# A change to a kernel

A Trainium2 kernel in raw Bass. Each change is traced through the code before it is run; then its result is given, and at the end why.

## The inputs

From the reference program:

~~~python
D_MODEL = 1024
BATCH = 1
SEQ = 512
DEPTH = 1
CHUNK = 64
MEM_LEN = 256
HEAD_DIM = 64
SB_HEADS = 8
SB_WIDTH = SB_HEADS * HEAD_DIM
POOL_WINDOWS = (2, 4, 8, 16)
POOL_GROUPS = 4
POOL_GROUP_DIM = 64
POOL_WIDTH = POOL_GROUPS * POOL_GROUP_DIM
X_HEADS = 4
X_WIDTH = X_HEADS * HEAD_DIM
N_BRANCH = 3
IN_COLS = 3 * SB_WIDTH + POOL_WIDTH + X_WIDTH + N_BRANCH * D_MODEL
Q_BLOCK = 128
N_GROUPS = 4
EXPERTS_PER_GROUP = 4
N_EXPERTS = N_GROUPS * EXPERTS_PER_GROUP
TOP_K = 2
EXPERT_FF = 512
EPS = 1e-6
kernel_name = "stickbreak_pool_memxattn_hiermoe_trunk"
_drawn_inputs = setup_inputs
def setup_inputs(seed: int = 0) -> dict:
    key = jax.random.key(seed)
    ks = jax.random.split(key, 24)
    f = jnp.float32
    L, D = DEPTH, D_MODEL
    def nrm(k, shape, fan_in):
        return jax.random.normal(k, shape, f) * (fan_in ** -0.5)
    def gain(k, shape):
        return 1.0 + 0.02 * jax.random.normal(k, shape, f)
    return {
        "x": jax.random.normal(ks[0], (BATCH, SEQ, D), f),
        "mem": jax.random.normal(ks[1], (BATCH, MEM_LEN, D), f),
        "norm_mix": gain(ks[2], (L, D)),
        "norm_mem": gain(ks[3], (L, D)),
        "w_in": nrm(ks[4], (L, D, IN_COLS), D),
        "w_pool": nrm(ks[5], (L, POOL_GROUPS, POOL_GROUP_DIM, POOL_GROUP_DIM), POOL_GROUP_DIM),
        "pool_scale": gain(ks[6], (L, POOL_WIDTH)),
        "w_kv_mem": nrm(ks[7], (L, D, 2 * X_WIDTH), D),
        "w_up_sb": nrm(ks[8], (L, SB_WIDTH, D), SB_WIDTH),
        "w_up_pool": nrm(ks[9], (L, POOL_WIDTH, D), POOL_WIDTH),
        "w_up_x": nrm(ks[10], (L, X_WIDTH, D), X_WIDTH),
        "w_out": nrm(ks[11], (L, D, D), D),
        "norm_ffn": gain(ks[12], (L, D)),
        "w_group": nrm(ks[13], (L, D, N_GROUPS), D),
        "b_group": 0.01 * jax.random.normal(ks[14], (L, N_GROUPS), f),
        "w_router": nrm(ks[15], (L, D, N_EXPERTS), D),
        "b_router": 0.01 * jax.random.normal(ks[16], (L, N_EXPERTS), f),
        "w_gate": nrm(ks[17], (L, N_EXPERTS, D, EXPERT_FF), D),
        "w_up": nrm(ks[18], (L, N_EXPERTS, D, EXPERT_FF), D),
        "w_down": nrm(ks[19], (L, N_EXPERTS, EXPERT_FF, D), EXPERT_FF),
        "norm_final": gain(ks[20], (D,)),
    }
def setup_inputs(seed=0):
    import zlib
    import numpy as np
    out = dict(_drawn_inputs(seed))
    spreads = {}
    factors = {'norm_mix': 2.848,
     'norm_mem': 8.0,
     'pool_scale': 11.289,
     'b_group': 35.248,
     'b_router': 52.688,
     'norm_final': 8.689,
     'norm_ffn': 8.0}
    for name, (base, spread) in spreads.items():
        noise = np.random.default_rng([zlib.crc32(name.encode()), seed]).standard_normal(out[name].shape)
        drawn = base * np.exp(spread * noise) if base else spread * noise
        out[name] = __import__('jax').numpy.asarray(drawn.astype(out[name].dtype))
    for name, factor in factors.items():
        out[name] = (out[name] * factor).astype(out[name].dtype)
    return out
~~~

## The kernel

This version passes the check below. Parts that the changes do not touch are left out, as marked.

~~~python
from contextlib import ExitStack
import concourse.bass as bass
from concourse import mybir
F32 = mybir.dt.float32
F32R = mybir.dt.float32r
BF16 = mybir.dt.bfloat16
I32 = mybir.dt.int32
U32 = mybir.dt.uint32
ALU = mybir.AluOpType
ACT = mybir.ActivationFunctionType
AX_X = mybir.AxisListType.X
P = 128
# ... lines 13 to 16 left out
S = 512
MEM = 256
DH = 64
HEADS = 8
XHEADS = 4
SBW = 512
PW = 256
XW = 256
NG, EPG, NE, FF = 4, 4, 16, 512
KD = D // P
TB = S // P
MB = MEM // P
# ... lines 29 to 34 left out
CW = 2048
# ... lines 36 to 41 left out
C_QX, C_U, C_KM, C_VM = 0, 1, 2, 3
C_V = (6, 9)
C_PAIR = (4, 5, 7, 8)
# ... lines 45 to 54 left out
ZW = 1280
# ... lines 56 to 64 left out
def build_trunk(nc, x, mem, norm_mix, norm_mem, w_in, w_pool, pool_scale, w_kv_mem, w_up_sb,
# ... lines 66 to 71 left out
    def sb(name, shape, dt, region, offset=None):
        size = 1
        for n in shape[1:]:
            size *= n
        size *= 2 if dt == BF16 else 4
        if offset is None:
            offset = cursor.get(region, 0)
            cursor[region] = offset + (size + 31) // 32 * 32
        return nc.alloc_sbuf_tensor_at(name, shape, dt, offset=at[region] + offset)
    KB = 1024
# ... lines 82 to 112 left out
    before = sb("before", [P, NE, NE], F32, "const")
# ... lines 114 to 132 left out
    ring_hi = sb("ring_hi", [P, SPLIT, CW], F32R, "ring_hi", 0)
    ring_lo = sb("ring_lo", [P, SPLIT, CW], F32R, "ring_lo", 0)
# ... lines 135 to 152 stand in the diff
    pT_lo = sb("pT_lo", [P, 4, S], F32R, "m", 72 * KB)
    mgT_hi = sb("mgT_hi", [P, KD, S], F32R, "m", 32 * KB)
    mgT_lo = sb("mgT_lo", [P, KD, S], F32R, "m", 48 * KB)
    xn = sb("xn", [P, TB, D], F32, "t", 0)
    memn = sb("memn", [P, MB, D], F32, "t", 16 * KB)
    junk = sb("junk", [P, D], F32, "t", 24 * KB)
    qx_hi = sb("qx_hi", [P, 2, S], F32R, "t", 0)
# ... lines 160 to 167 stand in the diff
    pool_a = sb("pool_a", [P, 2, U0 + S], F32, "t", 16 * KB + 8448)
    probs = [sb("probs0", [P, 8, MEM], F32, "m", 32 * KB), sb("probs1", [P, 8, MEM], F32, "t", 16 * KB)]
# ... lines 170 to 173 left out
    attn_hi = sb("attn_hi", [P, ZW], F32R, "t", 15 * KB)
    attn = [sb(f"attn{b}", [P, ZW], F32, "t", (20 + 5 * b) * KB) for b in range(2)]
    attn_lo = [sb(f"attn_lo{b}", [P, ZW], F32R, "t", (20 + 5 * b) * KB) for b in range(2)]
    sig = sb("sig", [P, 3, 2, S], F32, "t", 0)
    merged = sb("merged", [P, 2, S], F32, "t", 12 * KB)
    branch = sb("branch", [P, 2, S], F32, "t", 16 * KB)
# ... lines 180 to 218 left out
    def bank(b, n=1):
        return ps[:, 512 * b:512 * (b + n)]
# ... lines 221 to 223 left out
    h2_rows = nc.dram_tensor("h2_rows", [S, D], F32, kind="Internal").ap()
    y_rows = nc.dram_tensor("y_rows", [2 * S, D], F32, kind="Internal").ap()
    ctx = ExitStack()
    with ctx:
        sems = {}
        def sem(name):
            sems[name] = ctx.enter_context(nc.semaphore(name))
            return sems[name]
# ... lines 232 to 256 left out
        proj_h = sem("proj_h")
        proj_l = sem("proj_l")
# ... lines 259 to 266 left out
        v_h = sem("v_h")
        v_l = sem("v_l")
# ... lines 269 to 273 left out
        xs_norm = sem("xs_norm")
        xt_ps = sem("xt_ps")
# ... lines 276 to 281 stand in the diff
        z_ln = sem("z_ln")
        z_soft = sem("z_soft")
        soft_h = sem("soft_h")
        soft_l = sem("soft_l")
        tail_ps = sem("tail_ps")
        a_exp = sem("a_exp")
# ... lines 288 to 293 stand in the diff
        b_used = sem("b_used")
# ... lines 295 to 362 left out
        def split_count(c, less=0):
            n = upto(c, less)
            return n - DIRECT if c[0] >= C_MOE + DIRECT else n
        def upto(c, less=0):
            c0, i, per = c
            n = c0 + 1 - less
            return n if i is None else n + i * per
        def split_hi(act, c, width=CW):
            buf, full = raw_slot(c)
            act.wait_ge(full, raw_count(c))
            if C_MOE + DIRECT <= c[0] < C_MOE + DIRECT + SPLIT and c[1] is None:
                act.wait_ge(chunk_used, C_MOE)
            elif c[0] >= SPLIT or c[1] is not None:
                act.wait_ge(chunk_used, upto(c, SPLIT))
            act.activation(ring_hi[:, c[0] % SPLIT, 0:width], buf[:, 0:width], ACT.Copy).then_inc(hi_ready, 1)
        def split_lo(dve, c, width=CW):
            buf, _ = raw_slot(c)
            s = c[0] % SPLIT
            dve.wait_ge(hi_ready, split_count(c))
            dve.tensor_tensor(ring_lo[:, s, 0:width], buf[:, 0:width],
                              ring_hi[:, s, 0:width].bitcast(F32), ALU.subtract).then_inc(lo_ready, 1)
        def K(c0, i=None, per=0):
            return (c0, i, per)
        def after(eng, c):
            eng.wait_ge(chunk_used, upto(c))
        def width_of(c0):
# ... lines 389 to 394 stand in the diff
            return pe.matmul(out_ap, l_lo, r_hi, start=False, stop=stop, skip_group_check=True)
        @block.sync
        def _(sp):
# ... lines 398 to 406 left out
            def rows(w, k0, k1, c0, c1):
# ... lines 408 to 412 left out
            sp.dma_start(raw_a[:, 0, 0:1024].rearrange("p (k n) -> p k n", k=4),
                         rows(win, 0, 4, COL_QX, COL_QX + 256)).then_inc(qx_half, 16)
            load(K(C_QX), [((1024, CW, 4), rows(win, 4, KD, COL_QX, COL_QX + 256))])
            sp.dma_start(memn[:, :, :], mem[0].rearrange("(b p) d -> p b d", p=P)).then_inc(mem_in, 16)
            load(K(C_U), [((0, CW, KD), rows(win, 0, KD, COL_U, COL_U + 256))])
            load(K(C_KM), [((0, CW, KD), rows(wkv, 0, KD, 0, XW))])
            sp.wait_ge(lo_ready, C_VM - RAW + 1)
            load(K(C_VM), [((0, CW, KD), rows(wkv, 0, KD, XW, 2 * XW))])
            def load_pair(pr):
                sp.wait_ge(lo_ready, C_PAIR[pr] - RAW + 1)
                load(K(C_PAIR[pr]), [((0, 1024, KD), rows(win, 0, KD, pr * P, pr * P + P)),
                                     ((1024, 2048, KD), rows(win, 0, KD, COL_K + pr * P, COL_K + pr * P + P))])
            def load_v(half):
                sp.wait_ge(lo_ready, C_V[half] - RAW + 1)
                c0 = COL_V + 256 * half
                load(K(C_V[half]), [((0, CW, KD), rows(win, 0, KD, c0, c0 + 256))])
# ... lines 429 to 446 left out
            for i in range(4):
                half, kh = divmod(i, 2)
                sp.wait_ge(lo_ready, C_OUT + i - RAW + 1)
                load(K(C_OUT + i), [((0, CW, 4), rows(w_out[0], 4 * kh, 4 * kh + 4, half * 512, half * 512 + 512))])
# ... lines 451 to 532 left out
        def _(pool):
# ... lines 534 to 577 left out
            for g in range(4):
                lo = DH * (g % 2)
                pool.dma_start(wp[lo:lo + DH, g // 2, lo:lo + DH], w_pool[0, g]).then_inc(small_in, 16)
# ... lines 581 to 584 left out
            pool.wait_ge(av_ps, HEADS)
# ... lines 586 to 598 left out
            def x_load(tile, b, n):
# ... lines 600 to 605 left out
                pool.indirect_dma_start(xe[b][:, :], None, h2_rows[:, :],
                                        bass.IndirectOffsetOnAxis(x_col[b][:, :].bitcast(U32), 0),
                                        bounds_check=S - 1, oob_is_err=False).then_inc(xe_in[b], 16)
            def y_store(tile, b, earlier):
# ... lines 610 to 618 left out
                pool.indirect_dma_start(y_rows[:, :], bass.IndirectOffsetOnAxis(y_col[b][:, :].bitcast(U32), 0),
                                        ye[b][:, :], None, bounds_check=2 * S - 1, oob_is_err=False).then_inc(y_out[b], 16)
# ... lines 621 to 648 left out
        def _(act):
# ... lines 650 to 654 left out
            for t in range(TB):
# ... lines 656 to 661 left out
                root(slice(t, t + 1), t + 1)
            act.wait_ge(qx_half, 16)
            act.activation(ring_hi[:, 0, 0:1024], raw_a[:, 0, 0:1024], ACT.Copy).then_inc(qx_half, 1)
            act.wait_ge(raw_full[0], FULL)
            act.activation(ring_hi[:, 0, 1024:CW], raw_a[:, 0, 1024:CW], ACT.Copy).then_inc(hi_ready, 1)
            act.wait_ge(gains_ready, 1)
            for k in range(KD):
                act.wait_ge(hT_ps, k + 1)
                act.activation(hT_hi[:, k, :], bank(k), ACT.Copy,
                               scale=gains[:, k:k + 1]).then_inc(hT_h, 1)
            act.wait_ge(mem_in, 16)
            for b in range(MB):
# ... lines 674 to 676 left out
            root(slice(TB, TB + MB), TB + MB)
            split_hi(act, K(C_U))
            def proj_hi(c0, dst, src):
                after(act, K(c0))
                act.activation(dst, src, ACT.Copy).then_inc(proj_h, 1)
            proj_hi(C_QX, qx_hi[:, :, :], bank(0, 2))
            for b in range(4):
                act.wait_ge(memT_ps, b + 1)
                for k in (2 * b, 2 * b + 1):
                    act.activation(memT_hi[:, k, :], bank(4 + b)[:, (k % 2) * MEM:(k % 2 + 1) * MEM], ACT.Copy,
                                   scale=gains[:, KD + k:KD + k + 1]).then_inc(memT_h, 1)
            split_hi(act, K(C_KM))
            act.activation(negtri[:, :], tri_f[:, :], ACT.Copy).then_inc(consts_r, 1)
            act.activation(negones[:, :], ones_b[:, :], ACT.Copy, scale=-1.0).then_inc(consts_r, 1)
            act.activation(identb[:, :], ident[:, :], ACT.Copy).then_inc(consts_r, 1)
# ... lines 692 to 698 stand in the diff
                else:
                    act.wait_ge(q_ps, n // 2 + 1)
                dst = (k_hi if n % 2 else q_hi)[:, n // 2 % 2, :]
                act.activation(dst, bank(b), ACT.Copy, scale=1.0 if n % 2 else SCALE).then_inc(qk_h, 1)
            def v_hi_part(i, b):
                if i % 2:
# ... lines 705 to 712 stand in the diff
                    ins = act.activation(probs[r][:, i, :], bank(4, 4)[:, i * MEM:(i + 1) * MEM], ACT.Exp,
                                         bias=nmx[:, r, i:i + 1], scale=SCALE, accum_out=den[:, r, i:i + 1])
                ins.then_inc(xs_exp, 1)
            def cross_t(r):
                act.wait_ge(xt_ps, r + 1)
# ... lines 718 to 729 stand in the diff
            qk_hi(0, 2)
            qk_hi(1, 3)
            act.wait_ge(pool_ps, 1)
            for c in range(2):
                act.activation(plT_hi[:, c, :], bank(c), ACT.Copy,
                               scale=gains[:, 2 * KD + c:2 * KD + c + 1]).then_inc(pool_h, 1)
# ... lines 736 to 743 stand in the diff
            v_hi_part(0, 0)
            split_hi(act, K(C_PAIR[3]))
# ... lines 746 to 757 left out
            def soften(n):
                act.wait_ge(z_soft, n + 1)
                act.activation(soft_hi[:, :], soft[:, :], ACT.Copy).then_inc(soft_h, 1)
            def weigh(n):
                act.wait_ge(tail_ps, n + 1)
                if n >= 2:
# ... lines 764 to 777 stand in the diff
                a, b = 2 * p, 2 * p + 1
                weigh(a)
                soften(b)
                if p == 0:
                    qk_hi(5, 6)
                if p == 1:
                    qk_hi(6, 6)
# ... lines 785 to 796 stand in the diff
                    qk_hi(7, 6)
                if p < HEADS // 2 - 1:
                    logarithm(b + 2)
                if p == 1:
                    split_hi(act, K(C_MERGE))
                if p == 2:
                    split_hi(act, K(C_MERGE + 1))
            act.preload_act_table_set("sigmoid_and_others")
            with act.Fori(0, KD // 2) as dp:
                for i in range(PER_DP):
                    split_hi(act, K(C_MERGE + i + 2, dp, PER_DP), width_of(C_MERGE + (i + 2) % PER_DP))
                    if i < 3:
                        after(act, K(C_MERGE + i, dp, PER_DP))
# ... lines 810 to 815 left out
                act.activation(mgT_hi[:, bass.ds(dp * 2, 2), :], merged[:, :, :], ACT.Copy).then_inc(mg_h, 1)
            act.preload_act_table_set("sqrt_and_others")
            for i in range(2):
                split_hi(act, K(C_OUT + i + 2))
            def square(t):
                act.wait_ge(x2_ready, t + 1)
                act.wait_ge(ss_ready, MB + TB + t)
                act.activation(h2[:, t, :], x2[:, t, :], ACT.Square, accum_out=ss[:, 8 + t:9 + t]).then_inc(ss_ready, 1)
                root(slice(8 + t, 9 + t), MB + TB + t + 1)
            def x2T_evacuate(t):
                act.wait_ge(x2T_ps, t + 1)
                act.activation(x2T[:, t, 0:4, :], bank(2 - 2 * (t % 2)), ACT.Copy)
                act.activation(x2T[:, t, 4:8, :], bank(3 - 2 * (t % 2)), ACT.Copy).then_inc(x2T_a, 1)
# ... lines 829 to 837 left out
            act.activation(x2T[:, last, 0:4, :], bank(0), ACT.Copy).then_inc(x2T_a, 1)
            act.wait_ge(x2_ready, TB)
            act.wait_ge(ss_ready, MB + TB + last)
# ... lines 841 to 843 left out
            act.wait_ge(ss_ready, MB + 2 * TB)
            act.activation(std[:, 11:12], ss[:, 11:12], ACT.Sqrt, scale=1.0 / D, bias=ms[:, 6:7]).then_inc(std_ready, 1)
            split_hi(act, K(C_MOE + DIRECT))
            split_hi(act, K(C_MOE + DIRECT + 1))
            def xe_hi(n):
                for u in range(2):
                    act.wait_ge(xe_ps, 2 * n - 1 + u)
                    act.activation(xT_hi[:, 512 * u:512 * u + 512], bank(2 + u), ACT.Copy).then_inc(xe_h, 1)
            def silu(c):
                after(act, c)
                act.activation(silu_g[:, :], bank(0), ACT.Silu).then_inc(silu_ready, 1)
            def aT_h(n, hi=aT_hi):
                act.wait_ge(at_ps, n)
                act.activation(hi[:, :], bank(4), ACT.Copy).then_inc(at_h, 1)
            def y_half(c, b, free, yb=5):
                after(act, c)
                act.wait_ge(ye_free, free)
                act.activation(ye[b][:, 0:512], bank(yb), ACT.Copy).then_inc(y_a, 1)
            act.wait_ge(xe_ps, 1)
            for k in range(4):
                ins = act.activation(xT_f[:, k * P:(k + 1) * P], bank(2)[:, k * P:(k + 1) * P], ACT.Copy,
# ... lines 865 to 920 left out
            for t in range(TB):
                act.wait_ge(comb_ready, t + 1)
                act.wait_ge(ss_ready, MB + 2 * TB + t)
# ... lines 924 to 926 left out
        def _(pe):
# ... lines 928 to 942 left out
            def proj(b, wh, wl, o0, step):
                for k in range(KD):
                    o = o0 + k * step
                    ins = three(pe, bank(b), wh[:, o:o + P], wl[:, o:o + P], hT_hi[:, k, :], hT_lo[:, k, :],
# ... lines 947 to 950 left out
            for c in range(2):
                for k in range(KD):
# ... lines 953 to 957 left out
                    ins = three(pe, bank(c), wh[:, o:o + P], wl[:, o:o + P], hT_hi[:, k, :], hT_lo[:, k, :],
                                k == 0, k == KD - 1)
            ins.then_inc(chunk_used, 1)
            pe.wait_ge(xn_ready, TB + MB)
            for b in range(4):
                for k in (2 * b, 2 * b + 1):
                    for m in range(MB):
# ... lines 965 to 972 left out
            pe.wait_ge(proj_l, 1)
            for c in range(2):
                for k in range(KD):
                    o = k * 256 + c * P
                    ins = three(pe, bank(0)[:, c * MEM:(c + 1) * MEM], wh[:, o:o + P], wl[:, o:o + P],
                                memT_hi[:, k, :], memT_lo[:, k, :], k == 0, k == KD - 1)
            ins.then_inc(chunk_used, 1)
            wh, wl = chunk(K(C_VM))
            for m in range(MB):
                for k in range(KD):
                    ins = three(pe, bank(1)[:, m * XW:(m + 1) * XW], memT_hi[:, k, m * P:(m + 1) * P],
# ... lines 984 to 986 left out
            def cross_scores(r):
                if r == 0:
                    pe.wait_ge(proj_l, 2)
                else:
                    pe.wait_ge(xt_l, r)
                for t in range(TB):
                    for l, kx, first, end in ((qx_hi, km_hi, True, False), (qx_hi, km_lo, False, False),
                                              (qx_lo, km_hi, False, True)):
                        for h in range(2):
                            rows = slice(DH * h, DH * h + DH)
                            o = (h * TB + t) * MEM
                            ins = pe.matmul(bank(4, 4)[:, o:o + MEM], l[rows, r, t * P:(t + 1) * P], kx[rows, r, :],
                                            start=first, stop=end, skip_group_check=True)
                ins.then_inc(xs_ps, 1)
            def cross_transpose(r):
                pe.wait_ge(xs_norm, r + 1)
                for h in range(2):
                    for m in range(MB):
# ... lines 1005 to 1008 left out
            def cross_out(r):
                pe.wait_ge(xt_l, r + 1)
                if r == 0:
# ... lines 1012 to 1019 stand in the diff
                proj(b, wh, wl, 1024 * (n % 2), P).then_inc(chunk_used if n % 2 else q_ps, 1)
            def project_v(i, b):
                wh, wl = chunk(K(C_V[i // 2]))
                for u in range(2):
                    t = 2 * (i % 2) + u
                    for k in range(KD):
                        ins = three(pe, bank(b)[:, u * 256:(u + 1) * 256], hT_hi[:, k, t * P:(t + 1) * P],
# ... lines 1027 to 1034 left out
            pe.wait_ge(proj_l, 3)
# ... lines 1036 to 1041 left out
            project_qk(2, 2)
            cross_out(0)
# ... lines 1044 to 1050 stand in the diff
                rows = slice(DH * (n % 2), DH * (n % 2) + DH)
                pe.wait_ge(qk_l, 2 * (n // 2) + 2)
                if n == 0:
                    pe.wait_ge(consts_r, 3)
                    pe.wait_ge(v_l, 1)
                    pe.wait_ge(qk_l, 3)
                if n == 1:
                    pe.wait_ge(v_l, 2)
# ... lines 1059 to 1062 left out
                for sbk in (0, 1, 3, 2):
                    pe.matmul(zz[:, ZOFF[sbk]:ZOFF[sbk] + P], identb[:, :], negmask[:, :], start=sbk != 3, stop=False,
                              skip_group_check=True)
                for sbk in (0, 1, 3, 2):
                    keys = slice(sbk * P, sbk * P + P)
                    o, w = ZOFF[sbk], ZN[sbk]
                    ins = three(pe, zz[:, o:o + w], k_hi[rows, n // 2 % 2, keys], k_lo[rows, n // 2 % 2, keys],
                                q_hi[rows, n // 2 % 2, sbk * P:], q_lo[rows, n // 2 % 2, sbk * P:], False, True)
                ins.then_inc(z_ps, 1)
            def tails(n):
                pe.wait_ge(soft_l, n + 1)
                zz = bank(3 * (n % 2), 3)
                for sbk in range(TB):
                    for jb in range(sbk, TB):
                        o = ZOFF[sbk] + (jb - sbk) * P
                        j, w = ZOFF[jb], ZN[jb]
                        lhs = negtri if jb == sbk else negones
                        pe.matmul(zz[:, o:o + w], lhs[:, :], soft_hi[:, j:j + w], start=False, stop=False,
                                  skip_group_check=True)
                        ins = pe.matmul(zz[:, o:o + w], lhs[:, :], soft_lo[:, j:j + w], start=False,
                                        stop=jb == TB - 1, skip_group_check=True)
                ins.then_inc(tail_ps, 1)
            def values(m):
# ... lines 1086 to 1101 stand in the diff
                pe.wait_ge(a_exp, 2 * p)
                for h in range(2):
                    for sbk in (0, 1, 3, 2):
                        pe.matmul(bank(3 * h, 3)[:, ZOFF[sbk]:ZOFF[sbk] + P], identb[:, :], negmask[:, :],
                                  start=sbk != 3, stop=False, skip_group_check=True)
                for sbk in (0, 1, 3, 2):
                    keys = slice(sbk * P, sbk * P + P)
                    o, w = ZOFF[sbk], ZN[sbk]
                    for kx, qx, end in ((k_hi, q_hi, False), (k_hi, q_lo, False), (k_lo, q_hi, True)):
                        for h in range(2):
                            rows = slice(DH * h, DH * h + DH)
                            ins = pe.matmul(bank(3 * h, 3)[:, o:o + w], kx[rows, p % 2, keys], qx[rows, p % 2, sbk * P:],
                                            start=False, stop=end, skip_group_check=True)
                            if end and sbk == 2:
# ... lines 1116 to 1121 left out
            branches = ((sbT_hi, sbT_lo, 4), (plT_hi, plT_lo, 2), (xaT_hi, xaT_lo, 2))
            def gate_half(g, c, d, dp):
                wh, wl = chunk(K(C_MERGE + PER_DP * d + g, dp, PER_DP))
                return proj(GATE_BANK[g][c], wh, wl, c * P, 256)
# ... lines 1126 to 1132 stand in the diff
                for k in range(k0, k1):
                    o = P + k * 256
                    ins = three(pe, bank(GATE_BANK[0][1]), wh[:, o:o + P], wl[:, o:o + P], hT_hi[:, k, :], hT_lo[:, k, :],
                                k == 0, k == KD - 1)
                return ins
            def fill_a(p):
# ... lines 1139 to 1141 left out
                if p == 1:
                    pe.wait_ge(v_l, 3)
# ... lines 1144 to 1150 left out
            def fill_b(p):
# ... lines 1152 to 1157 left out
                if p == 2:
                    pe.wait_ge(v_l, 4)
# ... lines 1160 to 1171 left out
            def rest(d, dp):
# ... lines 1173 to 1176 left out
                pe.wait_ge(av_l, HEADS)
                pe.wait_ge(xo_l, 2)
                pe.wait_ge(pool_l, 2)
                for j, (bh, bl, kk) in enumerate(branches):
                    pe.wait_ge(g_sig, done + j + 1)
                    wh, wl = chunk(K(C_MERGE + PER_DP * d + 3 + j, dp, PER_DP))
                    for c in range(2):
                        for k in range(kk):
                            o = k * 256 + c * P
                            ins = three(pe, bank(GATE_BANK[j][c]), wh[:, o:o + P], wl[:, o:o + P], bh[:, k, :],
# ... lines 1187 to 1195 left out
            for kh in range(2):
                wh, wl = chunk(K(C_OUT + kh))
                for kk in range(4):
# ... lines 1199 to 1201 left out
                    for t in range(TB):
                        ins = three(pe, bank(t), mgT_hi[:, k, t * P:(t + 1) * P],
# ... lines 1204 to 1401 left out
        def _(dve):
# ... lines 1403 to 1413 left out
            def newton(cols):
# ... lines 1415 to 1419 left out
                if cols.stop - cols.start == 1:
                    link(dve.scalar_tensor_tensor(ms[:, cols], ms[:, cols], -0.5, three_halves[:, :], ALU.mult, ALU.add))
                else:
                    link(dve.tensor_scalar(ms[:, cols], ms[:, cols], -0.5, 1.5, ALU.mult, ALU.add))
# ... lines 1424 to 1426 left out
            for t in range(TB):
                rsqrt(slice(t, t + 1), t + 1)
# ... lines 1429 to 1444 left out
            rsqrt(slice(TB, TB + MB), TB + MB)
            for b in range(MB):
                dve.tensor_scalar(memn[:, b, :], memn[:, b, :], rstd[:, TB + b:TB + b + 1], None,
                                  ALU.mult).then_inc(xn_ready, 1)
            def less(dst, src, hi):
                return dve.tensor_tensor(dst, src, hi.bitcast(F32), ALU.subtract)
            def flat(ap):
                return ap.rearrange("p a b -> p (a b)")
            split_lo(dve, K(C_U))
            dve.wait_ge(proj_h, 1)
            less(flat(qx_lo[:, :, :]), bank(0, 2), flat(qx_hi[:, :, :])).then_inc(proj_l, 1)
# ... lines 1456 to 1461 left out
            split_lo(dve, K(C_KM))
# ... lines 1463 to 1465 left out
            after(dve, K(C_U))
            dve.tensor_copy(pool_u[:, :, U0:], bank(2, 2).rearrange("p (c t) -> p c t", c=2)).then_inc(pool_d, 1)
            split_lo(dve, K(C_VM))
            split_lo(dve, K(C_PAIR[0]))
            dve.wait_ge(proj_h, 2)
            less(flat(km_lo[:, :, :]), bank(0), flat(km_hi[:, :, :])).then_inc(proj_l, 1)
            dve.wait_ge(pool_d, 1)
            def window(dst, src, rows, c, shift):
                link(dve.tensor_tensor(dst[rows, c, U0:], src[rows, c, U0:], src[rows, c, U0 - shift:U0 + S - shift], ALU.add))
            lo_r, hi_r, all_r = slice(0, DH), slice(DH, P), slice(0, P)
# ... lines 1476 to 1480 left out
            window(pool_b, pool_a, all_r, 1, 2)
# ... lines 1482 to 1489 stand in the diff
                dve.tensor_scalar(nmx[:, r, :], nmx[:, r, :], -SCALE, None, ALU.mult).then_inc(xs_max, 1)
            cross_max(0)
# ... lines 1492 to 1499 left out
            def qk_lo(n, b):
                dve.wait_ge(qk_h, n + 1)
                hi, lo = (k_hi, k_lo) if n % 2 else (q_hi, q_lo)
                dve.scalar_tensor_tensor(lo[:, n // 2 % 2, :], bank(b), 1.0 if n % 2 else SCALE,
# ... lines 1504 to 1512 stand in the diff
                for i in range(8):
                    ins = dve.tensor_scalar(probs[r][:, i, :], probs[r][:, i, :], rden[:, r, i:i + 1], None, ALU.mult)
                ins.then_inc(xs_norm, 1)
# ... lines 1516 to 1527 stand in the diff
            qk_lo(1, 3)
            dve.wait_ge(pool_h, 2)
            for c in range(2):
                dve.scalar_tensor_tensor(plT_lo[:, c, :], bank(c), gains[:, 2 * KD + c:2 * KD + c + 1],
                                         plT_hi[:, c, :].bitcast(F32), ALU.mult, ALU.subtract).then_inc(pool_l, 1)
# ... lines 1533 to 1540 stand in the diff
            v_lo_part(0, 0)
            split_lo(dve, K(C_PAIR[3]))
            cross_t(1)
            def softplus(n):
# ... lines 1545 to 1547 left out
                dve.scalar_tensor_tensor(soft[:, :], bank(3 * (n % 2), 3)[:, 0:ZW], 0.0, log_in[:, :],
                                         ALU.max, ALU.add).then_inc(z_soft, 1)
            def soft_low(n):
                dve.wait_ge(soft_h, n + 1)
                dve.tensor_tensor(soft_lo[:, :], soft[:, :], soft_hi[:, :].bitcast(F32), ALU.subtract).then_inc(soft_l, 1)
            def weight_hi(n):
                dve.wait_ge(a_exp, n + 1)
                if n >= 1:
                    dve.wait_ge(av_ps, n)
                dve.tensor_copy(attn_hi[:, :], attn[n % 2][:, :]).then_inc(a_h, 1)
            def weight_lo(n):
                dve.wait_ge(a_h, n + 1)
                dve.tensor_tensor(attn_lo[n % 2][:, :], attn[n % 2][:, :], attn_hi[:, :].bitcast(F32),
                                  ALU.subtract).then_inc(a_l, 1)
# ... lines 1562 to 1573 stand in the diff
                softplus(b)
                weight_hi(a)
                soft_low(b)
                weight_lo(a)
                if p == 0:
                    qk_lo(5, 6)
                if p == 1:
# ... lines 1581 to 1596 stand in the diff
                    qk_lo(7, 6)
                if p == 1:
                    split_lo(dve, K(C_MERGE))
                if p == 2:
                    split_lo(dve, K(C_MERGE + 1))
            with dve.Fori(0, KD // 2) as dp:
                for i in range(PER_DP):
                    split_lo(dve, K(C_MERGE + i + 2, dp, PER_DP), width_of(C_MERGE + (i + 2) % PER_DP))
                    if i >= 3:
                        j = i - 3
                        after(dve, K(C_MERGE + i, dp, PER_DP))
# ... lines 1608 to 1618 left out
                        if j > 0:
                            dve.tensor_tensor(merged[:, :, :], merged[:, :, :], branch[:, :, :], ALU.add) \
# ... lines 1621 to 1624 left out
            split_lo(dve, K(C_OUT + 2))
            split_lo(dve, K(C_OUT + 3))
            link(dve.tensor_tensor(before[:, :, :], jm[:, :].unsqueeze(1).broadcast_to([P, NE, NE]),
                                   jm[:, :].unsqueeze(2).broadcast_to([P, NE, NE]), ALU.is_lt))
            link(dve.tensor_scalar(base_c[:, :], e128[:, :], -1.0, float((NE - 1) * P), ALU.mult, ALU.add))
            dve.wait_ge(xres_in, 16)
            after(dve, K(C_OUT + 1))
            for t in range(TB):
                dve.tensor_tensor(x2[:, t, 0:512], bank(t), x2[:, t, 0:512], ALU.add).then_inc(x2_half, 1)
# ... lines 1634 to 1641 left out
            def x2_half_b(t):
                if t < last:
                    dve.wait_ge(o_ps, t + 1)
                else:
                    after(dve, K(C_OUT + 3))
                dve.wait_ge(x2_half, t + 1)
                dve.tensor_tensor(x2[:, t, 512:1024], bank(4 + t), x2[:, t, 512:1024], ALU.add).then_inc(x2_ready, 1)
            def normed(t):
                rsqrt(slice(8 + t, 9 + t), MB + TB + t + 1)
# ... lines 1651 to 1656 left out
            early = slice(0, last)
            def choose(t0, t1):
                n = t1 - t0
                for t in range(t0, t1):
                    dve.wait_ge(lg_ps, t + 1)
                    o = 0 if t < last else 64
                    ins = dve.scalar_tensor_tensor(lgs[:, t, :], bank(LG[t])[:, o:o + lgw], rstd[:, 8 + t:9 + t],
                                                   bias_bc[:, :], ALU.mult, ALU.add)
# ... lines 1665 to 1716 left out
            dve.tensor_scalar(ms[:, 6:7], ss[:, 6:7], 1.0 / D, EPS, ALU.mult, ALU.add).then_inc(ms_a, 1)
# ... lines 1718 to 1722 left out
            dve.wait_ge(ss_ready, MB + 2 * TB)
# ... lines 1724 to 1726 left out
            dve.wait_ge(std_ready, MB + 2 * TB)
# ... lines 1728 to 1731 left out
            def xe_lo(n):
                for u in range(2):
                    part = slice(512 * u, 512 * u + 512)
                    dve.wait_ge(xe_h, 2 * n - 1 + u)
                    dve.tensor_tensor(xT_lo[:, part], bank(2 + u), xT_hi[:, part].bitcast(F32), ALU.subtract).then_inc(xe_l, 1)
# ... lines 1737 to 1864 left out
            for t in range(TB + 1):
                if t < TB:
# ... lines 1867 to 1869 left out
                    dve.scalar_tensor_tensor(x2[:, t, :], y_in[:, t, 1, :], wts[:, 1, t:t + 1], x2[:, t, :],
                                             ALU.mult, ALU.add).then_inc(comb_ready, 1)
# ... lines 1872 to 1893 left out
~~~

## The check

Each version is built for the chip and then run in the instruction-level simulator with its race detector on. The run must end, and the outputs must be finite and agree with the reference within bounds. A version can fail by a data race, a semaphore race, a deadlock, NaN or inf, wrong values, a read of memory that it has not written, or a refusal by the build. The simulator fills memory that was never written with NaN and refuses most reads of bytes that still belong to an earlier tile.

## Change 1, to the kernel above

~~~diff
--- before.py
+++ after.py
@@ -135,18 +135,19 @@
     raw_a = sb("raw_a", [P, RAW, CW], F32, "raw", 0)
     hT_hi = sb("hT_hi", [P, KD, S], F32R, "m", 0)
     hT_lo = sb("hT_lo", [P, KD, S], F32R, "m", 16 * KB)
-    v_hi = sb("v_hi", [P, TB, SBW], F32R, "m", 32 * KB)
-    v_lo = sb("v_lo", [P, TB, SBW], F32R, "m", 40 * KB)
+    v_st = sb("v_st", [P, TB, SBW // P, 4, DH], F32R, "m", 32 * KB)
     q_hi = sb("q_hi", [P, 2, S], F32R, "m", 48 * KB)
     q_lo = sb("q_lo", [P, 2, S], F32R, "m", 52 * KB)
     k_hi = sb("k_hi", [P, 2, S], F32R, "m", 56 * KB)
     k_lo = sb("k_lo", [P, 2, S], F32R, "m", 60 * KB)
     sbT_hi = sb("sbT_hi", [P, 4, S], F32R, "m", 64 * KB)
     sbT_lo = sb("sbT_lo", [P, 4, S], F32R, "m", 72 * KB)
+    sbT_f = sb("sbT_f", [P, 4, S], F32, "m", 72 * KB)
     plT_hi = sb("plT_hi", [P, 2, S], F32R, "m", 80 * KB)
     plT_lo = sb("plT_lo", [P, 2, S], F32R, "m", 84 * KB)
     xaT_hi = sb("xaT_hi", [P, 2, S], F32R, "m", 88 * KB)
     xaT_lo = sb("xaT_lo", [P, 2, S], F32R, "m", 92 * KB)
+    xaT_f = sb("xaT_f", [P, 2, S], F32, "m", 92 * KB)
     memT_hi = sb("memT_hi", [P, KD, MEM], F32R, "m", 64 * KB)
     memT_lo = sb("memT_lo", [P, KD, MEM], F32R, "m", 72 * KB)
     pT_hi = sb("pT_hi", [P, 4, S], F32R, "m", 64 * KB)
@@ -160,8 +161,7 @@
     qx_lo = sb("qx_lo", [P, 2, S], F32R, "t", 4 * KB)
     km_hi = sb("km_hi", [P, 2, MEM], F32R, "t", 8 * KB)
     km_lo = sb("km_lo", [P, 2, MEM], F32R, "t", 10 * KB)
-    vm_hi = sb("vm_hi", [P, MB, XW], F32R, "t", 12 * KB)
-    vm_lo = sb("vm_lo", [P, MB, XW], F32R, "t", 14 * KB)
+    vm_st = sb("vm_st", [P, MB, XW // P, 4, DH], F32R, "t", 12 * KB)
     U0 = 16
     pool_u = sb("pool_u", [P, 2, U0 + S], F32, "t", 16 * KB)
     pool_b = sb("pool_b", [P, 2, U0 + S], F32, "t", 16 * KB + 4224)
@@ -276,6 +276,8 @@
         xt_h = sem("xt_h")
         xt_l = sem("xt_l")
         xo_ps = sem("xo_ps")
+        xo_x = sem("xo_x")
+        xo_sum = sem("xo_sum")
         xo_h = sem("xo_h")
         xo_l = sem("xo_l")
         z_ps = sem("z_ps")
@@ -288,6 +290,8 @@
         a_h = sem("a_h")
         a_l = sem("a_l")
         av_ps = sem("av_ps")
+        av_x = sem("av_x")
+        av_sum = sem("av_sum")
         av_h = sem("av_h")
         av_l = sem("av_l")
         g_sig = sem("g_sig")
@@ -389,6 +393,12 @@
             if C_MERGE <= c0 < C_OUT:
                 return (CW, CW, CW, CW // 2, CW // 4, CW // 4)[(c0 - C_MERGE) % PER_DP]
             return CW
+        def head_rows(h):
+            return slice(DH * h, DH * h + DH)
+        def stacked(st, h):
+            return st[:, 2 * h:2 * h + 2, :].rearrange("p b d -> p (b d)")
+        def blocks(ap):
+            return ap.rearrange("p (r h d) -> p r h d", h=2, d=DH)
         def three(pe, out_ap, l_hi, l_lo, r_hi, r_lo, start, stop):
             pe.matmul(out_ap, l_hi, r_hi, start=start, stop=False, skip_group_check=True)
             pe.matmul(out_ap, l_hi, r_lo, start=False, stop=False, skip_group_check=True)
@@ -692,7 +702,10 @@
             split_hi(act, K(C_VM))
             split_hi(act, K(C_PAIR[0]))
             proj_hi(C_KM, km_hi[:, :, :], bank(0))
-            proj_hi(C_VM, vm_hi[:, :, :], bank(1))
+            after(act, K(C_VM))
+            for m in range(MB):
+                act.activation(vm_st[:, m, :, 0:4:3, :], blocks(bank(1)[:, m * XW:(m + 1) * XW]),
+                               ACT.Copy).then_inc(proj_h, 1)
             def qk_hi(n, b):
                 if n % 2:
                     after(act, K(C_PAIR[n // 2]))
@@ -705,8 +718,10 @@
                     after(act, K(C_V[i // 2]))
                 else:
                     act.wait_ge(v_ps, i // 2 + 1)
-                act.activation(v_hi[:, 2 * (i % 2):2 * (i % 2) + 2, 256 * (i // 2):256 * (i // 2) + 256],
-                               bank(b).rearrange("p (t n) -> p t n", t=2), ACT.Copy).then_inc(v_h, 1)
+                for u in range(2):
+                    ins = act.activation(v_st[:, 2 * (i % 2) + u, 2 * (i // 2):2 * (i // 2) + 2, 0:4:3, :],
+                                         blocks(bank(b)[:, u * 256:u * 256 + 256]), ACT.Copy)
+                ins.then_inc(v_h, 1)
             def cross_exp(r):
                 act.wait_ge(xs_max, r + 1)
                 for i in range(8):
@@ -718,12 +733,18 @@
                 if r > 0:
                     act.wait_ge(xo_ps, r)
                 act.activation(pT_hi[:, :, :], bank(4, 4), ACT.Copy).then_inc(xt_h, 1)
-            def cross_o(r):
+            def cross_x(r):
                 act.wait_ge(xo_ps, r + 1)
                 for h in range(2):
-                    rows = slice(DH * h, DH * h + DH)
-                    ins = act.activation(xaT_hi[rows, r, :], bank(6 * r + h)[rows, :], ACT.Copy)
-                ins.then_inc(xo_h, 1)
+                    ins = act.activation(xaT_f[head_rows(h), r, :], bank(6 * r + h)[head_rows(1 - h), :], ACT.Copy)
+                ins.then_inc(xo_x, 1)
+            def value_x(m):
+                act.wait_ge(av_ps, m + 1)
+                act.activation(sbT_f[head_rows(m % 2), m // 2, :], bank(7)[head_rows(1 - m % 2), :],
+                               ACT.Copy).then_inc(av_x, 1)
+            def cross_o(r):
+                act.wait_ge(xo_sum, r + 1)
+                act.activation(xaT_hi[:, r, :], xaT_f[:, r, :], ACT.Copy).then_inc(xo_h, 1)
             act.preload_act_table_set("natural_log_exp_and_others")
             cross_exp(0)
             split_hi(act, K(C_PAIR[1]))
@@ -736,8 +757,9 @@
             cross_t(0)
             split_hi(act, K(C_V[0]))
             qk_hi(2, 2)
+            cross_x(0)
+            split_hi(act, K(C_PAIR[2]))
             cross_o(0)
-            split_hi(act, K(C_PAIR[2]))
             act.wait_ge(pool_d, 2)
             cross_exp(1)
             qk_hi(3, 3)
@@ -764,14 +786,15 @@
                     act.wait_ge(av_ps, n - 1)
                 act.activation(attn[n % 2][:, :], scores(n), ACT.Exp).then_inc(a_exp, 1)
             def value_hi(m):
-                rows = slice(DH * (m % 2), DH * (m % 2) + DH)
-                act.wait_ge(av_ps, m + 1)
-                act.activation(sbT_hi[rows, m // 2, :], bank(7)[rows, :], ACT.Copy).then_inc(av_h, 1)
+                rows = head_rows(m % 2)
+                act.wait_ge(av_sum, m + 1)
+                act.activation(sbT_hi[rows, m // 2, :], sbT_f[rows, m // 2, :], ACT.Copy).then_inc(av_h, 1)
             logarithm(0)
             v_hi_part(1, 3)
-            cross_o(1)
+            cross_x(1)
             soften(0)
             split_hi(act, K(C_V[1]))
+            cross_o(1)
             logarithm(1)
             qk_hi(4, 6)
             for p in range(HEADS // 2):
@@ -785,12 +808,14 @@
                 if p == 2:
                     v_hi_part(3, 6)
                 weigh(b)
-                value_hi(a)
+                value_x(a)
                 if p < HEADS // 2 - 1:
                     logarithm(a + 2)
-                value_hi(b)
+                value_x(b)
                 if p < HEADS // 2 - 1:
                     soften(a + 2)
+                value_hi(a)
+                value_hi(b)
                 if p == 0:
                     v_hi_part(2, 6)
                 if p == 1:
@@ -1012,8 +1037,10 @@
                     pe.wait_ge(pool_l, 2)
                 for h in range(2):
                     for m in range(MB):
-                        ins = three(pe, bank(6 * r + h), vm_hi[:, m, r * P:(r + 1) * P], vm_lo[:, m, r * P:(r + 1) * P],
-                                    pT_hi[:, 2 * h + m, :], pT_lo[:, 2 * h + m, :], m == 0, m == MB - 1)
+                        pe.matmul(bank(6 * r + h), stacked(vm_st[:, m, r, :, :], h), pT_hi[:, 2 * h + m, :],
+                                  start=m == 0, stop=False, skip_group_check=True)
+                        ins = pe.matmul(bank(6 * r + h), stacked(vm_st[:, m, r, :, :], h), pT_lo[:, 2 * h + m, :],
+                                        start=False, stop=m == MB - 1, skip_group_check=True)
                 ins.then_inc(xo_ps, 1)
             def project_qk(n, b):
                 wh, wl = chunk(K(C_PAIR[n // 2]))
@@ -1044,7 +1071,7 @@
             cross_scores(1)
             pe.wait_ge(qk_l, 2)
             project_qk(3, 3)
-            pe.wait_ge(xo_l, 1)
+            pe.wait_ge(xo_sum, 1)
             project_v(0, 0)
             cross_transpose(1)
             def scores(n):
@@ -1086,16 +1113,17 @@
                 pr = m // 2
                 pe.wait_ge(a_l, m + 1)
                 if m >= 1:
-                    pe.wait_ge(av_l, m)
+                    pe.wait_ge(av_sum, m)
                 if m == 0:
                     pe.wait_ge(v_l, 2)
                 if m == HEADS // 2:
                     pe.wait_ge(v_l, 4)
                 for sbk in range(TB):
                     o, w = ZOFF[sbk], ZN[sbk]
-                    ins = three(pe, bank(7)[:, sbk * P:], v_hi[:, sbk, pr * P:(pr + 1) * P],
-                                v_lo[:, sbk, pr * P:(pr + 1) * P], attn_hi[:, o:o + w], attn_lo[m % 2][:, o:o + w],
-                                sbk == 0, sbk == TB - 1)
+                    pe.matmul(bank(7)[:, sbk * P:], stacked(v_st[:, sbk, pr, :, :], m % 2), attn_hi[:, o:o + w],
+                              start=sbk == 0, stop=False, skip_group_check=True)
+                    ins = pe.matmul(bank(7)[:, sbk * P:], stacked(v_st[:, sbk, pr, :, :], m % 2),
+                                    attn_lo[m % 2][:, o:o + w], start=False, stop=sbk == TB - 1, skip_group_check=True)
                 ins.then_inc(av_ps, 1)
             def scores_pair(p):
                 pe.wait_ge(qk_l, 2 * p + 2)
@@ -1126,7 +1154,7 @@
             def gate(g, d, dp):
                 gate_half(g, 0, d, dp)
                 gate_half(g, 1, d, dp).then_inc(chunk_used, 1)
-            pe.wait_ge(xo_l, 2)
+            pe.wait_ge(xo_sum, 2)
             project_qk(4, 6)
             def gate_part(k0, k1):
                 wh, wl = chunk(K(C_MERGE))
@@ -1482,8 +1510,10 @@
             window(pool_a, pool_b, all_r, 1, 4)
             window(pool_b, pool_a, hi_r, 1, 8)
             link(dve.tensor_copy(pool_a[hi_r, 1, U0:], pool_b[hi_r, 1, U0:]))
-            dve.wait_ge(proj_h, 3)
-            less(flat(vm_lo[:, :, :]), bank(1), flat(vm_hi[:, :, :])).then_inc(proj_l, 1)
+            dve.wait_ge(proj_h, 2 + MB)
+            for m in range(MB):
+                ins = less(vm_st[:, m, :, 1:3, :], blocks(bank(1)[:, m * XW:(m + 1) * XW]), vm_st[:, m, :, 0:4:3, :])
+            ins.then_inc(proj_l, 1)
             def cross_max(r):
                 dve.wait_ge(xs_ps, r + 1)
                 link(dve.tensor_reduce(nmx[:, r, :], bank(4, 4).rearrange("p (i m) -> p i m", m=MEM), AX_X, ALU.max))
@@ -1504,9 +1534,10 @@
                                          hi[:, n // 2 % 2, :].bitcast(F32), ALU.mult, ALU.subtract).then_inc(qk_l, 1)
             def v_lo_part(i, b):
                 dve.wait_ge(v_h, i + 1)
-                part = (slice(2 * (i % 2), 2 * (i % 2) + 2), slice(256 * (i // 2), 256 * (i // 2) + 256))
-                less(v_lo[:, part[0], part[1]], bank(b).rearrange("p (t n) -> p t n", t=2),
-                     v_hi[:, part[0], part[1]]).then_inc(v_l, 1)
+                for u in range(2):
+                    part = v_st[:, 2 * (i % 2) + u, 2 * (i // 2):2 * (i // 2) + 2, :, :]
+                    ins = less(part[:, :, 1:3, :], blocks(bank(b)[:, u * 256:u * 256 + 256]), part[:, :, 0:4:3, :])
+                ins.then_inc(v_l, 1)
             def cross_norm(r):
                 dve.wait_ge(xs_exp, r + 1)
                 link(dve.reciprocal(rden[:, r, :], den[:, r, :]))
@@ -1516,12 +1547,19 @@
             def cross_t(r):
                 dve.wait_ge(xt_h, r + 1)
                 less(flat(pT_lo[:, :, :]), bank(4, 4), flat(pT_hi[:, :, :])).then_inc(xt_l, 1)
+            def cross_sum(r):
+                dve.wait_ge(xo_x, r + 1)
+                for h in range(2):
+                    ins = dve.tensor_tensor(xaT_f[head_rows(h), r, :], bank(6 * r + h)[head_rows(h), :],
+                                            xaT_f[head_rows(h), r, :], ALU.add)
+                ins.then_inc(xo_sum, 1)
             def cross_o(r):
                 dve.wait_ge(xo_h, r + 1)
-                for h in range(2):
-                    rows = slice(DH * h, DH * h + DH)
-                    ins = less(xaT_lo[rows, r, :], bank(6 * r + h)[rows, :], xaT_hi[rows, r, :])
-                ins.then_inc(xo_l, 1)
+                less(xaT_lo[:, r, :], xaT_f[:, r, :], xaT_hi[:, r, :]).then_inc(xo_l, 1)
+            def value_sum(m):
+                rows = head_rows(m % 2)
+                dve.wait_ge(av_x, m + 1)
+                dve.tensor_tensor(sbT_f[rows, m // 2, :], bank(7)[rows, :], sbT_f[rows, m // 2, :], ALU.add).then_inc(av_sum, 1)
             cross_norm(0)
             split_lo(dve, K(C_PAIR[1]))
             qk_lo(0, 2)
@@ -1533,8 +1571,9 @@
             cross_t(0)
             split_lo(dve, K(C_V[0]))
             qk_lo(2, 2)
+            cross_sum(0)
+            cross_max(1)
             cross_o(0)
-            cross_max(1)
             split_lo(dve, K(C_PAIR[2]))
             cross_norm(1)
             qk_lo(3, 3)
@@ -1562,12 +1601,13 @@
             def value_lo(m):
                 rows = slice(DH * (m % 2), DH * (m % 2) + DH)
                 dve.wait_ge(av_h, m + 1)
-                less(sbT_lo[rows, m // 2, :], bank(7)[rows, :], sbT_hi[rows, m // 2, :]).then_inc(av_l, 1)
+                less(sbT_lo[rows, m // 2, :], sbT_f[rows, m // 2, :], sbT_hi[rows, m // 2, :]).then_inc(av_l, 1)
             softplus(0)
             v_lo_part(1, 3)
-            cross_o(1)
+            cross_sum(1)
             soft_low(0)
             split_lo(dve, K(C_V[1]))
+            cross_o(1)
             qk_lo(4, 6)
             for p in range(HEADS // 2):
                 a, b = 2 * p, 2 * p + 1
@@ -1581,16 +1621,18 @@
                     qk_lo(6, 6)
                 if p == 2:
                     v_lo_part(3, 6)
-                value_lo(a)
+                value_sum(a)
                 weight_hi(b)
                 weight_lo(b)
                 if p == HEADS // 2 - 1:
                     dve.sem_inc(b_used, 3)
                 if p < HEADS // 2 - 1:
                     softplus(a + 2)
-                value_lo(b)
+                value_sum(b)
                 if p < HEADS // 2 - 1:
                     soft_low(a + 2)
+                value_lo(a)
+                value_lo(b)
                 if p == 0:
                     v_lo_part(2, 6)
                 if p == 1:
~~~

### Trace

1. The hunks, in order.
- SBUF: `v_hi` and `v_lo` become `v_st` [P,4,4,4,64] at m 32 KB. `sbT_f` aliases `sbT_lo` (m 72 KB) and `xaT_f` aliases `xaT_lo` (m 92 KB). `vm_st` replaces `vm_hi`/`vm_lo` at t 12 KB.
- Semaphores `xo_x`, `xo_sum`, `av_x`, `av_sum`; helpers `head_rows`, `stacked`, `blocks`.
- ACT: VM high parts in two instructions (`proj_h` +2); `v_hi_part` in two instructions with one `v_h`; `cross_x`, `value_x`, changed `cross_o` and `value_hi`, reordered calls.
- PE: `cross_out` and `values` take two stacked matmuls instead of three; waits `xo_l` become `xo_sum`, and `av_l` becomes `av_sum`.
- DVE: VM low part and `v_lo_part` split; `cross_sum`, `value_sum` added; `cross_o`, `value_lo` read SBUF; calls reordered.

2. Sizes. `v_st` is 4·4·4·64·4 = 16384 bytes, m 32 to 48 KB, the union of the old pair, and `q_hi` starts at 48 KB. `vm_st` is 2·2·4·64·4 = 4096 bytes, t 12 to 16 KB, again the old union. `sbT_f` is 8 KB and `xaT_f` 4 KB, each exactly its low buffer. No space grows.

3. Layout arithmetic. `0:4:3` picks blocks 0 and 3 for the high parts of heads 0 and 1; `1:3` picks blocks 1 and 2 for the low parts. `stacked(st, 0)` is [hi0, lo0] and `stacked(st, 1)` is [lo1, hi1]. So head h has hi·p in output rows `head_rows(h)` and lo·p in `head_rows(1 - h)`. `cross_x` copies `bank(6 * r + h)[head_rows(1 - h), :]` to `xaT_f[head_rows(h), r, :]`, and `cross_sum` adds the bank's `head_rows(h)`. For m = 5, `value_x` reads rows 0..63, writes rows 64..127 of pair 2, and `value_sum` adds rows 64..127. The sum is (hi+lo)·(p_hi+p_lo): the old three products plus lo·lo. Values stay right.

4. Index coverage. Part i = 3, u = 1 writes t = 3, pairs 2:4; its source is 256 columns split as (r=2, h=2, d=64). Parts 0 and 1 fill pairs 0 and 1 for all t, and `values(0)` waits `v_l` 2. `values(4)` uses pair 2 and waits `v_l` 4. `cross_out` is covered by `proj_l` 3, since `cross_scores(0)` waits 2 and the printed line `pe.wait_ge(proj_l, 3)` precedes `cross_out(0)`. All four blocks are written before the first read.

5. Are the operands legal? The low-part `in1` has steps (256, 192, 1), three free dims; the Trainium skill's page on DVE operands gives tensor_tensor three 3-D patterns, and its SBUF page keeps partitions outside the step/count pairs. It fits. The ACT output has the same three free dims, within the 4-D layout. Partition steps all lie in dim 0. `stacked` merges two adjacent 64-element blocks, contiguous, 128 columns. Each `value_sum` has one PSUM input. The two SBUF inputs of the new `less` calls start on the same partition. The ACT copy between partition halves starts at 0 or 64, with 64 channels; the Trainium skill states no bar on that.

6. Does the accumulation survive? `bank(6 * r + h)`: m = 0 high starts, three more follow without start. `bank(7)[:, sbk * P:]`: sbk = 0 starts over all 512 columns and later sbk accumulate on subsets. One group per bank at a time. Closed by `start=sbk == 0`.

7. Old bytes under the new layout. Part 0 now writes m 32..40 KB, all of `probs0`, where previously only 32..36 KB of it was touched by part 0. The last readers of `probs0` are the PE transposes of r = 0. ACT enters part 0 after `v_ps` 1, posted by `project_v(0, 0)`, later in PE order; the skill says matmuls complete in program order. DVE follows `v_h` 1. The suspicion closes. `sbT_f` lies over `pT_lo` (72 KB): ACT writes it after `av_ps` 1; the PE's `cross_out(1)` read precedes `pe.wait_ge(xo_sum, 2)` and `values(0)`, and DVE's write of `pT_lo` precedes `xt_l` 2. It closes. `attn_hi` at t 15 KB covers the tail of `vm_st`; it is written after `a_exp` 1, behind `cross_out(1)` in the printed waits of `xo_sum` 2 and on through the tails.

8. PSUM reuse. Banks 0 and 1 for r = 0: ACT reads, posts `xo_x` 1, DVE reads, posts `xo_sum` 1, PE waits `xo_sum` 1 before `project_v(0, 0)`. Nobody reads the banks afterwards: `cross_o` takes `xaT_f`. Banks 6 and 7 for r = 1: `pe.wait_ge(xo_sum, 2)` before `project_qk(4, 6)`. Bank 7 per head: `pe.wait_ge(av_sum, m)`. ACT and DVE never read one bank together, since DVE waits `xo_x` or `av_x`. After head 7, `rest` still waits `av_l` 8, which follows `av_h` 8 and `av_sum` 8.

9. SBUF chain. Is the in-place low part racing ACT's read of `xaT_f`? ACT `cross_o` waits `xo_sum`, reads `xaT_f`, posts `xo_h`; DVE waits `xo_h` before overwriting it through `xaT_lo`. The same for `sbT_f`: `av_x`, `av_sum`, `av_h`. DVE's reread of its own sum passes through `av_sum` to ACT's `av_h`, so the same-engine hazard the skill warns of is covered. Elements keep their address in the in-place add and subtract.

10. Counts. `proj_h`: QX 1, KM 2, VM 3 and 4; DVE waits `2 + MB` = 4. KM still waits 2. `v_h` and `v_l` post once per part, on the second instruction. `xo_*` reach 2 and `av_*` reach 8. Each new semaphore has one incrementing engine.

11. Deadlock, before the head loop. ACT: `cross_x(0)`, split PAIR[2], `cross_o(0)`, `cross_exp(1)`. DVE: `cross_sum(0)`, `cross_max(1)`, `cross_o(0)`, split PAIR[2]. `cross_max(1)` needs `cross_scores(1)`, which waits only `xt_l` 1. ACT's split of chunk 7 needs `chunk_used` 8−SPLIT. SPLIT is not printed; even at 2 this is 6, met by `project_qk(3, 3)`, which stands before the PE's `xo_sum` wait. DVE then gets `xo_h` 1. For r = 1: ACT `cross_x(1)`, `soften(0)`, split V[1], `cross_o(1)`; DVE `cross_sum(1)`, `soft_low(0)`, split V[1], `cross_o(1)`. The PE needs only `xo_sum` 2, posted ahead of the split, so moving `cross_o(1)` behind it holds nothing up.

12. Deadlock in the loop, p = 0 (a = 0, b = 1). ACT: exp 0, soften 1, q/k 5, exp 1, `value_x(0)`, log 2, `value_x(1)`, soften 2, `value_hi(0)`, `value_hi(1)`. DVE: `value_sum(0)` waits `av_x` 1, then weights 1; PE `values(1)` waits `av_sum` 1 and `a_l` 2, both available. DVE softplus 2 takes log 2, posted before `value_x(1)`; `value_sum(1)` takes `av_x` 2; `soft_low(2)` takes soften 2, which needs only softplus 2. Then `value_hi` has `av_sum` 2, and `value_lo` has `av_h`. The middle trip p = 2 is the same with a = 4, where `values(4)` needs `v_l` 4; part 3's ACT and DVE calls still precede the value calls. At p = 3 the log, soften and softplus calls vanish; `b_used` is incremented after `weight_lo(7)` and only `av_x` 7 stands before it, where `av_h` 7 stood. No cycle forms.

13. Left-out lines. Other m tenants near 92 KB and some of the waits inside `scores` are not printed. `xaT_f` is first written after `xo_ps` 1, slightly earlier than `xaT_lo` was, but `xaT_hi` beside it was already written at that point.

14. Weighing. No printed line yields a fault. The riskiest new access is ACT's write of `sbT_f` over `pT_lo`, closed by `act.wait_ge(av_ps, m + 1)` behind `cross_out(1)` in PE order. A remaining risk is a refusal of the stepped or partition-crossing operands. The forecast is a pass.

Verdict before the run: it passes the check (chance of passing: 85 in 100).

### Result

The version passed the check. It also gave the right result on a Trainium2 chip.

## Why change 1 passed

A near version failed with a data race:

~~~text
RaceCondition: Single-core race (core 0)
WRITE(soft_hi_143) without proper synchronization with prior op READ(vm_st_134) which is PE instruction #541, but this WRITE is only synchronized with PE instructions through #539.
Prior Instruction I-2269 :  PE Matmult out=[dt.float32@ps_set+3072:[[4096, 128], [1, 512]]] in=[dt.float32r@pT_lo_124_set:[[2048, 128], [1, 512]], dt.float32r@vm_st_134_set+256:[[1024, 128], [1, 128]]] start_tensor_calc=False stop_tensor_calc=False tile_size=(128, 128) tile_position=(0, 0) 
[cut]
~~~

From that version to this one:

~~~diff
--- before.py
+++ after.py
@@ -792,6 +792,6 @@
             logarithm(0)
             v_hi_part(1, 3)
+            cross_x(1)
             soften(0)
-            cross_x(1)
             split_hi(act, K(C_V[1]))
             cross_o(1)
@@ -1605,6 +1605,6 @@
             softplus(0)
             v_lo_part(1, 3)
+            cross_sum(1)
             soft_low(0)
-            cross_sum(1)
             split_lo(dve, K(C_V[1]))
             cross_o(1)
~~~

The weakest point is the memory that `vm_st` shares with `soft_hi`. PE's `cross_out(1)` reads `vm_st`, and ACT's `soften(0)` writes `soft_hi`. `soften` waits only for `z_soft`, which does not cover those reads. What orders them is `cross_x(1)` standing before `soften(0)` on ACT: its `act.wait_ge(xo_ps, r + 1)` demands `xo_ps` 2, posted by the last matmul of `cross_out(1)`. The old kernel had the same wait at the same place, inside `cross_o(1)`.

The near version called `soften(0)` first. Its message names the pair: WRITE(soft_hi_143) against READ(vm_st_134), PE #541, with the write synchronized only through #539. The output offset 3072 is bank 6, so r = 1 and h = 0. The operands `vm_st` +256 and `pT_lo` +0 give m = 0, the first `pT_lo` matmul of `cross_out(1)`.

The rule comes from the message and the code: a write over bytes that another engine reads needs a wait that covers the last read. The overview skill page agrees that engines synchronize only through semaphores. The near version on a chip: not run. This version was right on the chip.

The trace in hindsight. The forecast was right. No step closed the pair that the near run exposes. Step 11 came nearest, following `cross_x(1)`, then `soften(0)`, but only for deadlock. Step 7 covered `attn_hi` over the tail of `vm_st` and never asked about `soft_hi`; step 14 ranked `sbT_f` over `pT_lo` as riskiest.

Step 7 is false in "all of probs0": part 0 writes t = 0, 1, pairs 0 and 1, which is 32..34 and 36..38 KB. "only 32..36 KB" was 32..33 and 34..35 KB. Step 12 is false in "only av_x 7 stands before it": `weight_hi(7)` also waits `a_exp` 8 and `av_ps` 7, and `weight_lo(7)` waits `a_h` 8. Its "the log, soften and softplus calls vanish" is also too wide: at p = 3 only the guarded calls go, while `soften(b)` and `softplus(b)` still run for head 7.

Step 13 left unseen tenants open and step 14 operand legality; the result settles both. `soft_hi`'s address is in left-out lines.

To carry over. When a change moves or replaces a call that carries a cross-engine wait, list every later write on that engine which reuses the bytes the other engine was reading, and check that the wait still stands before the first of them.
